# Two-layer hybrid sequence model with gated recurrent mixers and Strassen-style MLPs

A Trainium2 kernel in Tile, and a series of changes to it. Each change is traced through the code, then its result is given.

Weights arrive as 1024-column units; `need` hands them out in the order of `work_order()` and lets `prep` run up to three units ahead, splitting each into a high and a low part so that `mm3` can form a product from three matmuls on the TensorEngine. The first layer of each MLP is computed as 16 pairs of hidden tiles, with seven block products per pair: `APREP` is the order in which operands are prepared, `AOPS` the order in which they are used, and `APOS` maps one to the other. Operands come from two `raw` slots, sums of them take `t3` slots, and the split halves take three `whi` and three `wlo` slots. Results leave PSUM through `U` tiles and `ff_out`, which squares the rectified value and stores it to the DRAM tiles `fd` for the second layer. `ada_gen` is stepped alongside to compute the modulation `mod`; accesses to one tile are ordered by dependency, and slots of a tag are given at first write in code order.

## The inputs

The reference program's inputs, by name, type and shape:

~~~text
x_prompt: float32 [1, 1024, 1024]
x_sample: float32 [8, 1, 1024]
c_prompt: float32 [1, 1024]
c_sample: float32 [8, 1024]
state_hgrn: float32 [1, 8, 4, 128, 128]
state_shortconv: float32 [1, 8, 2, 512]
state_ssm: float32 [1, 8, 32, 64, 128]
state_mconv: float32 [1, 8, 3, 3072]
ada_w: float32 [2, 1024, 6144]
ada_b: float32 [2, 6144]
norm_mix: float32 [2, 1024]
norm_mlp: float32 [2, 1024]
norm_final: float32 [1024]
w_in_even: float32 [1, 1024, 3584]
hgrn_lb: float32 [2, 512]
hgrn_gnorm: float32 [1, 128]
sc_w: float32 [1, 3, 512]
w_out_even: float32 [1, 1024, 1024]
w_in_odd: float32 [1, 1024, 5152]
mconv_w: float32 [1, 4, 3072]
mconv_b: float32 [1, 3072]
dt_bias: float32 [1, 32]
a_log: float32 [1, 32]
d_skip: float32 [1, 32]
m_norm: float32 [1, 2048]
w_out_odd: float32 [1, 2048, 1024]
mlp_w1: float32 [2, 1024, 4096]
mlp_w2: float32 [2, 4096, 1024]
~~~

## The kernel

This version passes the check below. Parts that the changes do not touch are left out, as marked.

~~~python
from contextlib import ExitStack
import concourse.bass as bass
import concourse.tile as tile
from concourse import mybir
from concourse._compat import with_exitstack
F32 = mybir.dt.float32
F32R = mybir.dt.float32r
BF16 = mybir.dt.bfloat16
I32 = mybir.dt.int32
AF = mybir.ActivationFunctionType
ALU = mybir.AluOpType
P = 128
D = 1024
KT = 8
T = 1024
NS = 8
TT = T + NS
EPS = 1e-6
NFF = 32
BLK = ((0, 256, 256), (256, 264, 256), (520, 512, 512), (0, 520, 512))
HALF = (0, 0, 1, 0)
HALF_BLKS = ((0, 1), (2,))
HALF_N = (520, 512)
OFF = (0, 256, 0, 0)
GRP = ((0,), (1,), (2,), (0, 1))
W2 = 524
N2, N3E, N3O, N3M = 8, 14, 6, 8
AHEAD = 3
RATE_A, RATE_B, RATE_E = 0.9, 0.7, 1.0
FLUSH = 1
_V = {}
# ... lines 32 to 36 left out
NV = _n
CM = {"ident": (0, 128), "cmask": (128, 128), "dmask": (256, 128), "sel": (384, 16)}
NCM = 400
# ... lines 40 to 51 left out
def odd_order():
    bcx = lambda i: [("o", 32 + i % 4), ("o", 36 + i % 4)] + [("o", 16 + 4 * (i % 4) + m) for m in range(4)]
    z = lambda i: [("o", 4 * (i % 4) + m) for m in range(4)]
    out = lambda i: [("oo", 4 * (i % 4) + m) for m in range(4)]
    o = [("dt", 0)] + bcx(0)
    for i in range(8):
        if i == 3:
            o += z(3) + out(2) + [("dt", 0)] + bcx(4)
        else:
            o += (bcx(i + 1) if i < 7 else []) + z(i) + (out(i - 1) if i else [])
    return o + out(7)
HX = TT // 2
NPAIR = NFF // 2
LEAD, TAIL = 8, 2
PROD = (1, 6, 7, 5, 2, 4, 3)
ENDS = range(LEAD), range(NPAIR - TAIL, NPAIR)
SPLIT = {p for r in ENDS for p in r}
FRONT = [[(p, q) for p in r for q in (1, 2)] for r in ENDS]
BACK = lambda r, qs=PROD: [(p, q) for p in r for q in qs if p not in SPLIT or q not in (1, 2)]
AREST = (BACK(range(2, NPAIR - TAIL - 2)) + FRONT[1] + BACK(range(NPAIR - TAIL - 2, NPAIR - 1))
         + BACK((NPAIR - 1,), (6, 7, 4, 5, 3)))
AOPS = FRONT[0] + BACK((0, 1), (6, 7)) + BACK((0, 1), (5, 4, 3)) + AREST
APREP = (FRONT[0] + BACK((0,), (6, 7, 4, 3)) + BACK((1,), (6, 7)) + BACK((0, 1), (5,)) + BACK((1,), (4, 3)) + AREST)
APOS = {o: i for i, o in enumerate(APREP)}
def pair_tiles(p):
    return 8 * (p // 4) + p % 4, 8 * (p // 4) + p % 4 + 4
def work_order():
    o = []
    units = unit_order()
    for l in range(2):
        first = units.index((f"w1{l}", 0))
        o += units[:first] if l == 0 else odd_order()
        o += [(f"a{l}", j) for j in range(len(APREP) // 2)]
        for c in range(NFF // 4):
            o += [(f"w2{l}", 4 * c + j) for j in ((2, 3, 0, 1) if c == 0 else range(4))]
    return o
class Background:
    def __init__(self):
        self.gens = []
        self.width, self.rate, self.due = 2, 1.0, 0.0
    def add(self, g, first=False):
        self.gens.insert(0 if first else len(self.gens), g)
        return g
    def step(self, g):
        if next(g, self) is self:
            self.gens.remove(g)
    def tick(self, n=1):
        self.due += n * self.rate
        while self.due >= 1.0:
            self.due -= 1.0
            for g in self.gens[:self.width]:
                self.step(g)
    def drain(self, *which):
        for g in which:
            while g in self.gens:
                self.step(g if self.width == 1 else self.gens[0])
@with_exitstack
def kernel_body(ctx: ExitStack, tc: tile.TileContext, A: dict):
    nc = tc.nc
    V, S, PE = nc.vector, nc.scalar, nc.tensor
    cst = ctx.enter_context(tc.tile_pool(name="cst", bufs=1))
    big = ctx.enter_context(tc.tile_pool(name="big", bufs=1))
    wp = ctx.enter_context(tc.tile_pool(name="wp", bufs=1))
    tp = ctx.enter_context(tc.tile_pool(name="tp", bufs=1))
    dr = ctx.enter_context(tc.tile_pool(name="dr", bufs=1, space=bass.MemoryType.DRAM))
    class Phase:
        pool = ps = None
        n3 = 0
        extra_w = 0
    ph = Phase()
    def phase(ectx, name, n3=0, extra_w=0, nff=2):
        ph.pool = ectx.enter_context(tc.tile_pool(name=name, bufs=1))
        ph.n3, ph.extra_w, ph.nw, ph.nff = n3, extra_w, 0, nff
    def psum(ectx, name, npg=4, npsm=4, npd=0):
        ph.ps = ectx.enter_context(tc.tile_pool(name="ps" + name, bufs=1, space=bass.MemoryType.PSUM))
        ph.npg, ph.npsm, ph.npd = npg, npsm, npd
    def t2(w=W2, dt=F32):
        t = tp.tile([P, W2], dt, name="t2", tag="t2", bufs=N2)
        return t[:, :w]
    def t3(w=W2, dt=F32):
        t = ph.pool.tile([P, W2], dt, name="t3", tag="t3", bufs=ph.n3)
        return t[:, :w]
    def sm(w):
        t = tp.tile([P, 64], F32, name="sm", tag="sm", bufs=6)
        return t[:, :w]
    def pd():
        return ph.ps.tile([P, 2, 512], F32, name="pd", tag="pd", bufs=ph.npd)
    def pg():
        return ph.ps.tile([P, 512], F32, name="pg", tag="pg", bufs=ph.npg)
    def psm():
        if not ph.npsm:
            return ph.ps.tile([P, 2, 512], F32, name="pm", tag="pd", bufs=ph.npd)[:, 0]
        return ph.ps.tile([P, 512], F32, name="psm", tag="psm", bufs=ph.npsm)
    def dma(out, in_):
        nc.sync.dma_start(out=out, in_=in_)
    def dma_aux(out, in_):
        tc.keep_in_program_order(nc.gpsimd.dma_start(out=out, in_=in_))
    bg = Background()
    cv = cst.tile([P, NV], F32, name="cv")
    cm = cst.tile([P, NCM], F32, name="cm")
    ct = cst.tile([P, KT, 32], F32, name="ct")
# ... lines 153 to 155 left out
    def vec(name, i=0, w=1):
        o = _V[name][0]
        return cv[:, o + i:o + i + w]
# ... lines 159 to 162 left out
    ones = cst.tile([P, P], F32, name="ones")
    V.memset(ones, 1.0)
    scanm = cst.tile([P, 512], BF16, name="scanm")
    V.memset(scanm, 1.0)
    V.memset(scanm.rearrange("p (a t) -> p a t", t=64)[:, :, 0:1], 0.0)
    epst = cst.tile([P, 1], F32, name="epst")
    V.memset(epst, EPS)
    def new_x(dt=F32):
        return big.tile([P, KT, TT], dt, name="x", tag="x")
    x = new_x()
    table = [None]
    def act(out, in_, func, **kw):
        if func in (AF.Exp, AF.Ln):
            if table[0] != "le":
                tc.keep_in_program_order(S.preload_act_table_set("natural_log_exp_and_others"))
                table[0] = "le"
        elif func in (AF.Sigmoid, AF.Silu):
            table[0] = func
        S.activation(out, in_, func, **kw)
    mod = cst.tile([P, 96, 9], F32, name="mod")
    act(ct, ct, AF.Silu)
    def ada_gen(l, alloc, rest=None):
        todo = [(12 * l + 4 * g, k) for g in range(3) for k in range(KT)]
        raws = []
        def load():
            if todo:
                i, k = todo.pop(0)
                rs = [alloc(512) for _ in range(4)]
                for j, raw in enumerate(rs):
                    dma(raw, A["ada"][i + j][:, k * 512:k * 512 + 512])
                raws.append(rs)
        load()
        yield
        for g in range(3):
            pt = psm()
            if not raws:
                load()
            for k in range(KT):
                for j, raw in enumerate(raws.pop(0)):
                    PE.matmul(pt[32 * j:32 * j + 32], ct[:, k], raw, start=k == 0, stop=k == KT - 1,
                              tile_position=(0, 32 * j))
                if (g, k) != (rest, KT - 1):
                    load()
                yield
            st = alloc(512)
            S.copy(st, pt)
            pm = psm()
            for q in range(4):
                PE.transpose(pm[:, q * P:q * P + P], st[:, q * P:q * P + P], ident)
            i0 = 48 * l + 16 * g
            V.tensor_add(mod[:, i0:i0 + 16, :].rearrange("p (j q) b -> p j q b", q=4),
                         pm.rearrange("p (q j b) -> p j q b", q=4, j=4)[:, :, :, 0:9],
                         vec("adab", i0, 16).rearrange("p (j q) -> p j q", q=4).unsqueeze(3)
                         .broadcast_to([P, 4, 4, 9]))
            yield
    ada = [iter(())]
    def ada_steps(n):
        for _ in range(n):
            next(ada[0], None)
    def mi(l, comp):
        return l * 48 + comp * 8
    def make_amod(l, comp, nname, a=None, ks=slice(0, KT)):
        if a is None:
            a = cst.tile([P, KT, 9], F32, name="am", tag="am", bufs=2)
        i, n = mi(l, comp) + ks.start, ks.stop - ks.start
        V.tensor_scalar(a[:, ks], mod[:, i:i + n, :], -0.5, -0.5, op0=ALU.mult, op1=ALU.add)
        V.tensor_mul(a[:, ks], a[:, ks], vec(nname, l * 8 + ks.start, n).unsqueeze(2).broadcast_to([P, n, 9]))
        return a
    order = work_order()
    WIDX = {}
    for u in unit_order():
        if u not in WIDX:
            WIDX[u] = len(WIDX)
    wpos = [0]
    units = []
    limit = [0]
    def load_unit(kind, idx):
        raw = wp.tile([P, 1024], F32, name="raw", tag="raw", bufs=2)
        dma(raw, A["W"][WIDX[(kind, idx)]])
        return raw
    asrc = {}
    def operand(l, p, q):
        key = (l, p)
        m1, m2 = pair_tiles(p)
        if key not in asrc:
            r = asrc[key] = {}
            w = load_unit(f"w1{l}", m1)
            a11, a12 = w[:, 0:512], w[:, 512:1024]
            r[1], r[2] = a11, a12
            w = load_unit(f"w1{l}", m2)
            a21, a22 = w[:, 0:512], w[:, 512:1024]
            r[4] = a22
            r[5], r[6] = t3(512), t3(512)
            V.tensor_add(r[5], a21, a22)
            V.tensor_add(r[6], r[5], a11)
            r["a"] = a11, a12, a21, r[6]
        r = asrc[key]
        if q in (7, 3):
            a11, a12, a21, s2 = r["a"]
            r[q] = t3(512)
            V.tensor_add(r[q], *((a11, a21) if q == 7 else (a12, s2)))
        return r.pop(q)
    def prep(kind, idx):
        pool, sfx, n = wp, "", 3
        if ph.extra_w:
            ph.nw += 1
            if ph.nw % (3 + ph.extra_w) < ph.extra_w:
                pool, sfx, n = ph.pool, "x", ph.extra_w
        if (kind[:2], idx) == ("w2", NFF - 1):
            t = big.tile([P, 4160], F32R, name="wx", tag="hB", bufs=2)
            hi, lo = t[:, 0:1024], t[:, 1024:2048]
            raw = load_unit(kind, idx)
            S.copy(hi, raw)
            V.tensor_sub(lo, raw, hi.bitcast(F32))
            return hi, lo
        hi = pool.tile([P, 1024], F32R, name="whi", tag="whi" + sfx, bufs=n)
        lo = pool.tile([P, 1024], F32R, name="wlo", tag="wlo" + sfx, bufs=n)
        if kind[0] == "a":
            l, ops = int(kind[1]), APREP[2 * idx:2 * idx + 2]
            if ops in ([(p, 1), (p, 2)] for p in SPLIT):
                raw = load_unit(f"w1{l}", pair_tiles(ops[0][0])[0])
                S.copy(hi, raw)
                V.tensor_sub(lo, raw, hi.bitcast(F32))
                return hi, lo
            for i in range(2):
                src = operand(l, *ops[i])
                c = slice(512 * i, 512 * i + 512)
                S.copy(hi[:, c], src)
                V.tensor_sub(lo[:, c], src, hi[:, c].bitcast(F32))
            return hi, lo
        raw = load_unit(kind, idx)
        S.copy(hi, raw)
        V.tensor_sub(lo, raw, hi.bitcast(F32))
        return hi, lo
    def need(kind, idx):
        i = wpos[0]
        assert order[i] == (kind, idx), (i, order[i], kind, idx)
        wpos[0] += 1
        if kind[0] != "a":
            ada_steps(1)
        while len(units) <= min(i + AHEAD, max(i, limit[0] - 1)):
            units.append(prep(*order[len(units)]))
        u, units[i] = units[i], None
        return u
    def mm3(pt, trip, first=True, last=True):
        n = len(trip)
        for i, (wh, wl, xh, xl) in enumerate(trip):
            PE.matmul(pt, wh, xh, start=first and i == 0, stop=False)
            PE.matmul(pt, wh, xl, start=False, stop=False)
            PE.matmul(pt, wl, xh, start=False, stop=last and i == n - 1)
    def new_h(hf, tag=None):
        n = HALF_N[hf]
        tag = tag or ("hA", "hB")[hf]
        hh = big.tile([P, KT, n], F32R, name="hh", tag=tag, bufs=2, padded_shape=[P, KT, 520])
        hl = big.tile([P, KT, n], F32R, name="hl", tag=tag, bufs=2, padded_shape=[P, KT, 520])
        return hh, hl
    H = [None, None]
    hgen = {}
    def hsl(k, b):
        n, hf, o = BLK[b][1], HALF[b], OFF[b]
        return H[hf][0][:, k, o:o + n], H[hf][1][:, k, o:o + n]
    def h_trip(unit, b, ks=range(KT)):
        hi, lo = unit
        return [(hi[:, k * P:k * P + P], lo[:, k * P:k * P + P]) + hsl(k, b) for k in ks]
    def gemm_h(unit, b):
        pt = pg()[:, :BLK[b][1]]
        mm3(pt, h_trip(unit, b))
        return pt
    def rms(sq, n):
        out = []
        for o, w in ((0, n),) if n <= 512 else ((0, 256), (256, n - 256)):
            pt = psm()
            PE.matmul(pt[:, :w], ones, sq[:, o:o + w], start=True, stop=True)
            out.append((o, w, pt))
        return out
    def newton(pts, n, cnt, l=None):
        l = t2(n) if l is None else l
        v = t2(n)
        for o, w, pt in pts:
            act(l[:, o:o + w], pt[:, :w], AF.Ln, bias=epst, scale=1.0 / cnt)
            S.activation(v[:, o:o + w], pt[:, :w], AF.Identity, bias=epst, scale=1.0 / cnt)
        act(l, l, AF.Exp, scale=-0.5)
        q = t2(n)
        S.activation(q, l, AF.Square)
        V.tensor_mul(q, q, v)
        V.scalar_tensor_tensor(l, q, 3.0, l, op0=ALU.subtract, op1=ALU.mult)
        return l
    class Norm:
        def __init__(self, b):
            self.b, self.acc, self.prev = b, None, None
        def add(self, m):
            s, n, _ = BLK[self.b]
            if self.acc is None:
                self.acc = t2(n)
                S.activation(self.acc, x[:, m, s:s + n], AF.Square)
            else:
                q = t2(n)
                S.activation(q, x[:, m, s:s + n], AF.Square)
                V.tensor_add(self.acc, self.acc, q)
        def rstd(self, r=None):
            s, n, _ = BLK[self.b]
            return newton(rms(self.acc, n), n, D, r)
        def finish(self, am, shi):
            for _ in self.finish_gen(am, shi):
                pass
        def finish_gen(self, am, shi, r=None):
# ... lines 369 to 373 left out
            for k in range(KT):
                q = t2(npr)
                V.scalar_tensor_tensor(q, x[:, k, s:s + npr], am[:, k, 0:1], r[:, :npr], op0=ALU.mult, op1=ALU.mult)
                hs = hh[:, k, o:o + npr]
# ... lines 378 to 390 left out
    class Resid:
        def __init__(self, gi):
            self.gi = gi
            self.acc = tp.tile([P, KT, NS], F32, name="racc", tag="racc", bufs=2)
            V.memset(self.acc, 0.0)
        def add(self, m, b, pt):
            s, n, npr = BLK[b]
            V.scalar_tensor_tensor(x[:, m, s:s + npr], pt[:, :npr], mod[:, self.gi + m, 0:1], x[:, m, s:s + npr],
                                   op0=ALU.mult, op1=ALU.add)
            if npr < n:
                V.tensor_add(self.acc[:, m, :], pt[:, npr:n], self.acc[:, m, :])
        def fin_sample(self, m):
            V.tensor_mul(self.acc[:, m, :], self.acc[:, m, :], mod[:, self.gi + m, 1:9])
            V.tensor_add(x[:, m, 512:520], x[:, m, 512:520], self.acc[:, m, :])
    def out_tile(ws, srcs, res, m, b):
        n = BLK[b][1]
        pt = pg()
        mm3(pt[:, :n], [w + s(b) for w, s in zip(ws, srcs)])
        res.add(m, b, pt[:, :n])
    def out_seq(ws, srcs, res):
        seq = [(m, b) for m in range(KT) for b in range(3)]
        seq[:6] = [(0, 0), (0, 1), (1, 0), (1, 1), (0, 2), (1, 2)]
        for i, (m, b) in enumerate(seq):
            out_tile(ws(m), srcs, res, m, b)
            if i % 2:
                bg.tick()
    def late(nm, gen):
        for m in range(KT):
            nm.add(m)
            if m % 2:
                yield
        for _ in range(4):
            yield
        yield from gen
    def out_last(ws, srcs, res, grps, last, lazy=()):
        for g in grps:
            nm = Norm(g) if last(g) else None
            for m in range(KT):
                for b in GRP[g]:
                    out_tile(ws(m), srcs, res, m, b)
                if 1 in GRP[g]:
                    res.fin_sample(m)
                if nm and g not in lazy:
                    nm.add(m)
                if g != 0 or m == 1:
# ... lines 436 to 439 left out
    def rows(units):
        return lambda m: [(hi[:, m * P:m * P + P], lo[:, m * P:m * P + P]) for hi, lo in units]
    def quads(units):
        return lambda m: [(units[m // 2][0][:, c:c + P], units[m // 2][1][:, c:c + P])
                          for c in range(m % 2 * P, 1024, 256)]
    FW = 1040
    def new_ff():
        return (ph.pool.tile([P, FW], F32R, name="ffh", tag="ffh", bufs=ph.nff),
                ph.pool.tile([P, FW], F32R, name="ffl", tag="ffl", bufs=ph.nff))
    def ff_src(ff):
        return lambda b: (ff[0][:, BLK[b][0]:BLK[b][0] + BLK[b][1]], ff[1][:, BLK[b][0]:BLK[b][0] + BLK[b][1]])
    def split_to(hi, lo, src):
        S.copy(hi, src)
        V.tensor_sub(lo, src, hi.bitcast(F32))
    M = {}
    xd = dr.tile([P, KT, TT], F32, name="xd")
    def spill(b):
        s, n, _ = BLK[b]
        for k in range(0, KT, 2):
            dma_aux(xd[:, k:k + 2, s:s + n], x[:, k:k + 2, s:s + n])
    def mlp_norm(nm, am, shi, r=None):
        b = nm.b
        s, n, npr = BLK[b]
        if b == 3:
            M["B1"] = [big.tile([P, KT, HX], F32R, name="hh", tag="hA", bufs=2, padded_shape=[P, KT, 520])
# ... lines 465 to 473 left out
        for k in range(KT):
# ... lines 475 to 477 left out
            if b == 3:
                split_to(M["B1"][0][:, k], M["B1"][1][:, k], x[:, k, 0:HX])
            if k % 2:
                yield
    def mlp_sums():
        hs = lambda k, i: x[:, k, i * HX:i * HX + HX]
        Q = [big.tile([P, KT, HX], F32R, name="hh", tag="hB", bufs=2, padded_shape=[P, KT, 520]) for _ in range(2)]
        R = [ph.pool.tile([P, KT, HX], F32R, name="hr", tag="hr", bufs=2, padded_shape=[P, KT, 520]) for _ in range(2)]
# ... lines 486 to 493 left out
        yield
        h2 = lambda k, i: x[:, k:k + 2, i * HX:i * HX + HX]
        o2 = lambda t, k: (t[0][:, k:k + 2], t[1][:, k:k + 2])
        for k in (0, 2):
# ... lines 498 to 504 left out
    def mlp_more_sums():
        hs = lambda k, i: x[:, k, i * HX:i * HX + HX]
        h2 = lambda k, i: x[:, k:k + 2, i * HX:i * HX + HX]
        o2 = lambda t, k: (t[0][:, k:k + 2], t[1][:, k:k + 2])
        Q, R = M["Q"], M["R"]
        for k in (0, 2):
# ... lines 511 to 513 left out
            yield
        ts = [t2(HX) for _ in range(4)]
        for k in range(4):
            V.tensor_sub(ts[k], hs(k, 0), hs(4 + k, 0))
        yield
        X = M["X"] = new_x(F32R)
        M[4] = [(X[:, k, 0:HX], X[:, k, HX:TT]) for k in range(4)]
        for k in range(4):
            split_to(*M[4][k], ts[k])
            if k % 2:
                yield
    def mlp(l, ctx_b, res, last, lorder=(3, 2)):
        nonlocal x
        bg.width = 1
        fd = [dr.tile([P, 2, TT], F32R, name="fd", tag=f"fd{i}") for i in range(NFF)]
        v2 = lambda a: a.rearrange("p (a t) -> p a t", a=2)
        saved, keep, U = {}, {}, {}
        stage = [0]
        def ff_out(m, half, src, sign):
            r = src
            S.activation(r, r, AF.Relu, scale=sign)
            S.activation(r, r, AF.Square)
            if stage[0] is None:
                hi, lo = t2(HX, F32R), t2(HX, F32R)
                split_to(hi, lo, r)
                for i, a in enumerate((hi, lo)):
                    dma_aux(fd[m][:, i, half * HX:half * HX + HX], a)
            else:
                k = 4 + stage[0] % 4
                stage[0] += 1
                hi, lo = (M["X"][:, k, i * HX:i * HX + HX] for i in range(2))
                split_to(hi, lo, r)
                dma_aux(fd[m][:, :, half * HX:half * HX + HX], v2(M["X"][:, k]))
        def product(w, q, pt):
            o, (hi, lo) = w
            for hb in range(2):
                c = slice(hb * HX // 2, (hb + 1) * HX // 2)
                mm3(pt[:, hb, 0:HX // 2], [(hi[:, o + k * P:o + k * P + P], lo[:, o + k * P:o + k * P + P],
                                            M[q][k][0][:, c], M[q][k][1][:, c]) for k in range(4)])
        def load_ff(c):
            pool, tag = ((big, "hA"), (ph.pool, "hr"), (big, "hB"), (ph.pool, "hr"), (big, "hB"), (ph.pool, "hr"),
                         (big, "hA"), (ph.pool, "hr"))[c]
            ffs = [pool.tile([P, 4, FW], F32R, name="ffc", tag=tag, bufs=2) for _ in range(2)]
            yield ffs
            for j in range(4):
                for i in range(2):
                    dma_aux(ffs[i][:, j, 0:TT], fd[4 * c + j][:, i])
                    yield
        def kept(p):
            if p in SPLIT and p not in saved:
                saved[p] = t3(HX)
                dma_aux(saved[p], keep[p])
        e = ctx.enter_context(ExitStack())
        psum(e, f"a{l}", 0, 0, 4)
        ada_steps(3)
        got, ffs = [], None
        for i, (p, q) in enumerate(AOPS):
            n = APOS[p, q]
            while len(got) <= n // 2:
                got.append(need(f"a{l}", len(got)))
            if i == 0:
                stage[0] = None
                bg.drain(hgen.pop(3, None))
                sums = bg.add(mlp_sums())
                bg.step(sums)
            elif i == 2 * LEAD:
                bg.drain(hgen.pop(2), sums)
                sums = bg.add(mlp_more_sums())
            elif i == 2 * LEAD + 4:
                bg.drain(sums)
                stage[0] = 0
            elif p == NPAIR - 1 and q not in (1, 2):
                stage[0] = None
            if q == 6:
                kept(p)
            elif q == 4 and p + 1 in keep:
                kept(p + 1)
            w = 512 * (n % 2), got[n // 2]
            m1, m2 = pair_tiles(p)
            pt = pd()
            product(w, q, pt)
            pv = pt[:, :, 0:HX // 2]
            if q == 1:
                U[p, 1] = t2(HX)
                S.copy(v2(U[p, 1]), pv)
                if p in SPLIT:
                    keep[p] = dr.tile([P, HX], F32, name="kept", tag=f"kept{p}")
                    dma_aux(keep[p], U[p, 1])
            elif q == 6:
                U[p, 1], U[p, 2] = saved.pop(p, U[p, 1]), t2(HX)
                V.tensor_sub(v2(U[p, 2]), v2(U[p, 1]), pv)
            elif q == 7:
                U[p, 3] = t2(HX)
                V.tensor_add(v2(U[p, 3]), pv, v2(U[p, 2]))
            elif q == 5:
                c = t2(HX)
                V.tensor_add(v2(c), pv, v2(U[p, 3]))
                V.tensor_add(v2(U[p, 2]), pv, v2(U[p, 2]))
                ff_out(m2, 1, c, -1.0)
            elif q == 2:
                c = t2(HX) if p in SPLIT else U[p, 1]
                V.tensor_add(v2(c), pv, v2(U[p, 1]))
                ff_out(m1, 0, c, 1.0)
            elif q == 4:
                c = U[p, 3] if p < NPAIR - 1 else t2(HX)
                V.tensor_add(v2(c), pv, v2(U[p, 3]))
                ff_out(m2, 0, c, -1.0)
                if p == NPAIR - 1:
                    x = new_x()
                    for k in (4, 5, 6, 7, 0, 1, 2, 3):
                        dma_aux(x[:, k], xd[:, k])
            else:
                V.tensor_add(v2(U[p, 2]), pv, v2(U[p, 2]))
                ff_out(m1, 1, U[p, 2], 1.0)
            if (p, q) == FRONT[1][-1]:
                ff0 = load_ff(0)
                ffs = next(ff0)
            elif ffs:
                next(ff0, None)
            bg.tick(2)
            if i < 2 * LEAD:
                ada_steps(1)
        e.close()
        psum(ctx_b, f"b{l}", 6, 2)
        NCH = NFF // 4
        for c in range(NCH):
            if c:
                ffs, *_ = load_ff(c)
            srcs = [ff_src((ffs[0][:, j], ffs[1][:, j])) for j in range(4)]
            if c < NCH - 1:
                for j in (2, 3, 0, 1) if c == 0 else range(4):
                    ws = quads({j: need(f"w2{l}", 4 * c + j)})
                    for m in (2 * j, 2 * j + 1):
                        for b in range(3):
                            out_tile(ws(m), srcs, res, m, b)
                            bg.tick()
            else:
                out_last(quads([need(f"w2{l}", 4 * c + j) for j in range(4)]), srcs, res, lorder, last)
    lbt = cst.tile([P, 4], F32, name="lbt")
    lbo = cst.tile([P, 4], F32, name="lbo")
# ... lines 654 to 664 left out
    gnh = cst.tile([P, 1], F32, name="gnh")
    scs = cst.tile([P, 4, NS, 2], F32, name="scs")
    scp_o = cst.tile([P, 4, 2], F32, name="scp_o")
    def unit_gemm(unit, blks, evac):
        for b in blks:
            pt = gemm_h(unit, b)
            evac(b, OFF[b], BLK[b][1], pt)
            bg.tick(BLK[b][2] // 256)
    def hgrn_gen(h, hf, st, carry, ff):
# ... lines 674 to 677 left out
        V.tensor_scalar(f, f, lbo[:, h:h + 1], lbt[:, h:h + 1], op0=ALU.mult, op1=ALU.add)
        k = t3(n)
        V.tensor_scalar(k, f, -1.0, 1.0, op0=ALU.mult, op1=ALU.add)
        if hf == 0:
# ... lines 682 to 685 left out
        B = f[:, :512]
# ... lines 687 to 694 left out
        dec = ee[:, 8:12]
        o = t3(n)
        dm = o[:, :512]
        V.tensor_sub(v8(dm), B8, B8[:, :, 31:32].broadcast_to([P, 8, 64]))
        kd = t3(512)
        act(kd, dm, AF.Exp, scale=-1.0)
        ge = t3(512)
        V.tensor_sub(v8(ge), B8[:, :, 63:64].broadcast_to([P, 8, 64]), B8)
        act(ge, ge, AF.Exp)
        V.tensor_mul(kd, kd, k[:, :512])
        xx = t3(512)
        g4, x4 = v4(ge), v4(xx)
        V.tensor_mul(x4[:, :, 0:64], g4[:, :, 0:64], k4[:, :, 0:64])
# ... lines 708 to 734 left out
        yield
        while "v" not in st:
            yield
        vt = st.pop("v")
# ... lines 739 to 741 left out
        if hf == 0:
            vd = dr.tile([NS, P], F32, name="vd", tag="vd", bufs=2)
# ... lines 744 to 756 left out
        Ss = []
        Sh = t3(512)
        yield
        for sb in range(4):
            Ss.append(carry.get("S"))
            Sn = Sh[:, sb * P:sb * P + P]
            if Ss[-1] is None:
# ... lines 764 to 770 left out
        if hf == 0:
            vb = [t2(512), t2(512)]
            for qq in range(2):
                dma(vb[qq], vd[4 * qq:4 * qq + 4].rearrange("(o b) p -> o (b p)", o=1).broadcast_to([P, 512]))
        yield
        po = psm()
        for sb in range(4):
            c = slice(sb * P, sb * P + P)
            PE.matmul(po[:, c], vn[:, c], at[:, c], start=True, stop=Ss[sb] is None)
            if Ss[sb] is not None:
                PE.matmul(po[:, c], Ss[sb], B[:, c], start=False, stop=True)
        S.copy(o[:, :512], po)
        yield
        if hf == 0:
            stts = []
            for qq in range(2):
                stt = t2(512)
                dma(stt, A["st_hg"][h][:, qq * 512:qq * 512 + 512])
                for bb in range(4):
# ... lines 790 to 792 left out
                    V.scalar_tensor_tensor(stt[:, c], vb[qq][:, c], fs[:, 8 + b:9 + b], stt[:, c],
                                           op0=ALU.mult, op1=ALU.add)
                stts.append(stt)
                yield
            pq = psm()
# ... lines 798 to 802 left out
            S.copy(o[:, 512:520], pq[:, 0:8])
        while "g" not in st:
            yield
        g = st.pop("g")
        t0 = 520 * hf
        sq = t2(n)
        S.activation(sq, o, AF.Square)
        yield
# ... lines 811 to 817 left out
    def head(h, ff):
        carry = {}
        gens = []
        for hf in range(2):
            st = {}
            if hf and h == 0:
                bg.drain(hgen.pop(2))
            def evac(name, func):
# ... lines 826 to 837 left out
            def run(name, kind_idx, func):
                u = need(*kind_idx)
                unit_gemm(u, HALF_BLKS[hf], evac(name, func))
# ... lines 841 to 860 left out
        def ev_c(b, o, n, pt):
            S.copy(cgs[HALF[b]][:, o:o + n], pt)
# ... lines 863 to 891 left out
    def conv_gate(outs, ff):
        def ev(b, o, n, pt):
            s = BLK[b][0]
            c = outs[HALF[b]][:, o:o + n]
            V.tensor_mul(c, pt, c)
            split_to(ff[0][:, s:s + n], ff[1][:, s:s + n], c)
        return ev
# ... lines 899 to 929 left out
    na = cst.tile([P, 1], F32, name="na")
# ... lines 931 to 933 left out
    def dtile(w=136):
        t = ph.pool.tile([P, 136], F32, name="dtr", tag="dtr", bufs=4)
        return t[:, :w]
    def odd_dt(hf, o):
# ... lines 938 to 940 left out
        hs3 = ph.pool.tile([P, 4, P], F32, name="hs3", tag="hs3", bufs=2)
        def ev(b, oo, n, pt):
            r0 = OFF[b] // P
            for rr in range(BLK[b][2] // P):
                r = r0 + rr
                S.activation(raw[32 * r:32 * r + 32, 0:P], pt[32 * r:32 * r + 32, rr * P:rr * P + P], AF.Identity,
                             bias=vec("dtb")[32 * r:32 * r + 32])
            if b == 1:
                S.activation(raw[:, P:nt], pt[:, 256:264], AF.Identity, bias=vec("dtb"))
# ... lines 950 to 968 left out
        csd = dr.tile([P, P], F32, name="csd", tag="csd", bufs=2)
# ... lines 970 to 972 left out
        esd = dr.tile([P, P], F32, name="esd", tag="esd", bufs=2)
        dma(esd, ecs)
        cdd = dr.tile([P, 1], F32, name="cdd", tag="cdd", bufs=2)
# ... lines 976 to 981 left out
        if hf == 0:
            sd = dr.tile([2, 32, NS], F32, name="sd")
# ... lines 984 to 987 left out
            o.dts = ph.pool.tile([P, 2, 16, NS], F32, name="dts")
            for q in range(2):
                sv = sd[q].rearrange("(m h) b -> h m b", h=2)
                for hh in range(2):
                    dma(o.dts[64 * hh:64 * hh + 64, q], sv[hh:hh + 1].broadcast_to([64, 16, NS]))
        def rest():
            yield
            yield
            pt = psm()
            PE.transpose(pt[:, 0:P], dtt[:, 0:P], ident)
            PE.transpose(pt[:, P:2 * P], cs[:, 0:P], ident)
            PE.transpose(pt[:, 2 * P:3 * P], dl, ident)
            o.nat = hs3[:, 0:3]
            V.tensor_copy(o.nat.rearrange("p a t -> p (a t)"), pt[:, 0:3 * P])
# ... lines 1002 to 1027 left out
    def odd_bcx(hf, g, o, before):
        par = 4 * (g % 2)
        n = HALF_N[hf]
        dst = [o.bcz[:, par, 0:n], o.bcz[:, par + 1, 0:n]] + [o.xy[:, par + m, 0:n] for m in range(4)]
        ts = [16 + g, 20 + g] + [4 * g + m for m in range(4)]
        for i in range(6):
            if i == 2:
                before()
            odd_conv(hf, ts[i], need("o", 16 + ts[i]), dst[i])
            silus.append(dst[i])
    silus = []
    def flush_silus():
        for d in silus:
            act(d, d, AF.Silu)
        silus.clear()
    def odd_ssd(hf, g, o):
# ... lines 1044 to 1050 left out
        def load(r):
            hs = 32 * r + 8 * g
            Rs = []
            for q in range(2):
                R = t2(512)
                dma(R, o.csd[hs + 4 * q:hs + 4 * q + 4].rearrange("(o h) t -> o (h t)", o=1).broadcast_to([P, 512]))
                Rs.append(R)
            return Rs
        def load_e(r):
            hs = 32 * r + 8 * g
            if hf == 0 and r == 0:
                return None
            E = t2(512)
            for hh in range(2):
                ev = o.esd[hs:hs + 8].rearrange("(m h) t -> h m t", h=2)[hh:hh + 1]
                dma(E[64 * hh:64 * hh + 64].rearrange("p (m t) -> p m t", t=P), ev.broadcast_to([64, 4, P]))
            return E
# ... lines 1068 to 1081 left out
        for r in range(4):
# ... lines 1083 to 1101 left out
            E = load_e(r)
# ... lines 1103 to 1132 left out
    def alternate(*gs):
        gs = list(gs)
        while gs:
            for g in list(gs):
                if next(g, None_) is None_:
                    gs.remove(g)
                else:
                    yield
    None_ = object()
    def odd_sample(g, o):
        par = 4 * (g % 2)
        ds = []
        for i in range(2):
            d = dr.tile([NS, P], F32, name="bcd", tag="bcd", bufs=4)
# ... lines 1147 to 1150 left out
        dx = tp.tile([P, 4, 16], F32, name="dx", tag="dx", bufs=2)
# ... lines 1152 to 1177 left out
    def odd_z(hf, g, o):
        par = 4 * (g % 2)
        n = HALF_N[hf]
        for m in range(4):
            z = o.bcz[:, (2, 3, 6, 7)[m], 0:n]
            def ev(b, oo, nb, pt):
                S.copy(z[:, oo:oo + nb], pt)
            unit_gemm(need("o", 4 * g + m), HALF_BLKS[hf], ev)
            silus.append(z)
    def odd_norm(hf, g, o, srcs, spare=False):
        par = 4 * (g % 2)
        n = HALF_N[hf]
        acc = None
        for m in range(4):
            y = o.xy[:, par + m, 0:n]
            V.tensor_mul(y, y, o.bcz[:, (2, 3, 6, 7)[m], 0:n])
            q = t2(n)
            S.activation(q, y, AF.Square)
            if acc is None:
# ... lines 1197 to 1205 left out
        if spare:
            fs = [(t3(512, F32R), t2(512, F32R)) for _ in range(4)]
        else:
            fh = [new_ff(), new_ff()]
        yield
        for m in range(4):
# ... lines 1212 to 1218 left out
            def src(b, f=f, f0=f0):
                oo = OFF[b]
                nb = BLK[b][1]
                return f[0][:, f0 + oo:f0 + oo + nb], f[1][:, f0 + oo:f0 + oo + nb]
            srcs.append(src)
            if m == 1:
                yield
    def odd_mixer(res, norm_half, last):
        nonlocal halo, mst, mxs
        halo = ph.pool.tile([P, 24, 3], F32, name="halo")
        mst = ph.pool.tile([P, 3, 24, NS], F32, name="mst")
        mxs = ph.pool.tile([P, 24, NS], F32, name="mxs")
# ... lines 1231 to 1234 left out
        o.mn = cst.tile([P, 16], F32, name="mn")
        V.tensor_scalar(o.mn, vec("mnorm", 0, 16), -0.5, None, op0=ALU.mult)
        Sp = ph.pool.tile([P, 4, 512], F32, name="ssd_state")
        o.S = [Sp[:, g] for g in range(4)]
        o.xy = big.tile([P, 8, 520], F32, name="xy", tag="hB", bufs=2)
        o.bcz = big.tile([P, 8, 520], F32, name="bcz", tag="hB", bufs=2)
# ... lines 1241 to 1249 left out
            def before():
                if i >= 2:
                    norm(i - 2)
                    bg.drain(ng[i - 2])
# ... lines 1254 to 1258 left out
        def z(i):
            if i >= 1:
                norm(i - 1)
            odd_z(i // 4, i % 4, oh[i // 4])
        def norm(i, spare=False):
            if ng[i] is None:
                bg.drain(ssd[i])
                flush_silus()
                ng[i] = bg.add(odd_norm(i // 4, i % 4, oh[i // 4], srcs[i], spare), True)
                bg.step(ng[i])
                bg.step(ng[i])
        def out(i):
# ... lines 1271 to 1273 left out
            for j in range(4):
                ws = quads({j: need("oo", 4 * (i % 4) + j)})
                for m in (2 * j, 2 * j + 1):
                    for b in blks:
# ... lines 1278 to 1318 left out
    def upto(name):
        ends = {"even": [k for k, u in enumerate(order) if u[0] == "eo"][-1] + 1,
                "mlp0": [k for k, u in enumerate(order) if u[0] == "w20"][-1] + 1,
                "odd": [k for k, u in enumerate(order) if u[0] == "oo"][-1] + 1, "mlp1": len(order)}
        limit[0] = ends[name]
    state = {}
    with ExitStack() as e:
# ... lines 1326 to 1328 left out
        def load_x(g):
            c = slice(BLK[g][0], BLK[g][0] + BLK[g][1])
            for q in range(2):
                dma(x[:, 4 * q:4 * q + 4, c], A["xT"][:, 4 * q:4 * q + 4, c])
        ada[0] = ada_gen(0, t3)
        load_x(3)
        nm = Norm(3)
# ... lines 1336 to 1338 left out
        H[0], H[1] = new_h(0), new_h(1)
        ada_steps(KT + 2)
        am = make_amod(0, 1, "nmix")
        for _ in nm.finish_gen(am, mi(0, 0), r):
            pass
        def second():
            load_x(2)
            nm = Norm(2)
            for m in range(KT):
                nm.add(m)
                if m % 2:
                    yield
            yield from nm.finish_gen(am, mi(0, 0))
        hgen[2] = bg.add(second())
        def to_mlp0(b):
            def gen(nm):
                if b == 3:
                    state["am"] = make_amod(0, 4, "nmlp")
                spill(b)
                yield from mlp_norm(nm, state["am"], mi(0, 3))
            return gen
        even_mixer(Resid(mi(0, 2)), to_mlp0)
        ada_steps(99)
    def to_odd(b):
        def gen(nm):
            state["am1"] = make_amod(1, 1, "nmix")
            H[0] = new_h(0)
            yield from nm.finish_gen(state["am1"], mi(1, 0))
        return gen if b == 3 else None
    with ExitStack() as e:
        phase(e, "mlp0", n3=N3M)
        upto("mlp0")
        ada[0] = ada_gen(1, lambda w: t2(w) if ph.npg else t3(w), 1)
        mlp(0, e, Resid(mi(0, 5)), to_odd)
        ada_steps(99)
        bg.drain(*bg.gens)
    def half_norm(b, hf, tag, amod, comp):
        r = []
        def sums():
            if state.get(amod) is None:
                state[amod] = make_amod(1, 4, "nmlp")
            nm = Norm(b)
            for m in range(KT):
                nm.add(m)
                if m % 2:
                    yield
            r.append(nm)
            r.append(nm.rstd(ph.pool.tile([P, W2], F32, name="rh", tag="rh", bufs=1)[:, :BLK[b][1]]))
        def finish():
            if comp:
                spill(b)
                yield
                yield from mlp_norm(r[0], state[amod], mi(1, comp), r[1])
            else:
                H[hf] = new_h(hf, tag)
                yield from r[0].finish_gen(state[amod], mi(1, comp), r[1])
        return sums, finish
    def to_mlp1(nm):
        spill(2)
        hgen[2] = bg.add(mlp_norm(nm, state["am2"], mi(1, 3)))
# ... lines 1399 to 1404 left out
    nf = cst.tile([P, KT], F32, name="nf")
    V.tensor_scalar(nf, vec("nfin", 0, 8), -0.5, None, op0=ALU.mult)
    def to_out(nm):
        s, n, _ = BLK[nm.b]
        r = nm.rstd()
        yield
        for m in range(KT):
            y = x[:, m, s:s + n]
            V.scalar_tensor_tensor(y, y, nf[:, m:m + 1], r, op0=ALU.mult, op1=ALU.mult)
            if m % 2:
                dma(A["o_y"][m - 1:m + 1, :, s:s + n].rearrange("m p t -> p m t"), x[:, m - 1:m + 1, s:s + n])
                yield
# ... lines 1417 to 1421 left out
_OUTS = {"o_y": (KT, P, TT), "o_hgp": (4, P, P), "o_hgs": (4, P, NS * P), "o_scp": (P, 4, 2), "o_scs": (P, 4, NS, 2),
         "o_ssp": (4, P, 512), "o_sss": (16, P, NS * P), "o_mcp": (P, 24, 3), "o_mcs": (P, 3, 24, NS)}
def pack(inputs):
    import numpy as np
    I = {k: np.asarray(v) for k, v in inputs.items()}
# ... lines 1427 to 1434 left out
    aw = I["ada_w"]
    out["ada"] = f(aw.reshape(2, KT, P, 12, 512).transpose(0, 3, 2, 1, 4).reshape(24, P, KT * 512))
    ch = lambda a: a.reshape(-1, P).T
    cols = {"adab": ch(I["ada_b"]), "nmix": ch(I["norm_mix"]), "nmlp": ch(I["norm_mlp"]), "nfin": ch(I["norm_final"]),
            "lb": ch(I["hgrn_lb"]), "gn": ch(I["hgrn_gnorm"]), "scw": ch(I["sc_w"]), "mcw": ch(I["mconv_w"]),
            "mcb": ch(I["mconv_b"]), "mnorm": ch(I["m_norm"]), "dtb": np.tile(I["dt_bias"][0], 4)[:, None],
            "alog": np.tile(I["a_log"][0], 4)[:, None],
# ... lines 1442 to 1454 left out
    dtw = np.tile(wo[:, 5120:5152], (1, 4))
# ... lines 1456 to 1463 left out
    W = np.empty((len(seen), P, 1024), np.float32)
    for n, (kind, idx) in enumerate(seen):
        W[n] = get[kind](idx)
    out["W"] = W
    out["st_hg"] = f(I["state_hgrn"][0].transpose(1, 2, 0, 3).reshape(4, P, NS * P))
# ... lines 1469 to 1486 left out
def kernel(**inputs):
# ... lines 1488 to 1494 left out
    for name, a in arrays.items():
        aps[name] = nc.dram_tensor(name, a.shape, _mybir.dt.from_np(a.dtype), kind="ExternalInput").ap()
    for name, shape in _OUTS.items():
        aps[name] = nc.dram_tensor(name, shape, _mybir.dt.float32, kind="ExternalOutput").ap()
# ... lines 1499 to 1503 left out
~~~

## The check

Each version is built for the chip and then run in the instruction-level simulator with its race detector on. The run must end, and the outputs must be finite and agree with the reference within bounds. A version can fail by a data race (a PSUM bank conflict among them), a semaphore race, a deadlock, NaN or inf, wrong values, a read of memory that it has not written, or a refusal by the build. The simulator fills memory that was never written with NaN and refuses most reads of bytes that still belong to an earlier tile. Tile gives a tile its slot at its first write; tiles of one tag take their slots in the order in which the code first writes them, while other ready work may be reordered; a deadlock over slots is found when the kernel is built.

## Change 1, to the kernel above

~~~diff
--- before.py
+++ after.py
@@ -278,7 +278,7 @@
         hi = pool.tile([P, 1024], F32R, name="whi", tag="whi" + sfx, bufs=n)
         lo = pool.tile([P, 1024], F32R, name="wlo", tag="wlo" + sfx, bufs=n)
         if kind[0] == "a":
-            l, ops = int(kind[1]), APREP[2 * idx:2 * idx + 2]
+            l, ops = int(kind[1]), AOPS[2 * idx:2 * idx + 2]
             if ops in ([(p, 1), (p, 2)] for p in SPLIT):
                 raw = load_unit(f"w1{l}", pair_tiles(ops[0][0])[0])
                 S.copy(hi, raw)
~~~

The change makes prep choose the two operands of each first-layer MLP unit from AOPS instead of APREP, while mlp still looks units up through APOS. Two things are to be checked: whether the half of got[n // 2] that product reads holds the operand of (p, q), and whether operand finishes reading a pair's raw tiles before load_unit needs their two slots for another pair.

`AOPS` and `APREP` agree up to index 17 and from index 23 on. At 18 to 22 `AOPS` has (1,6), (1,7), (0,5), (0,4), (0,3), where `APREP` has (0,4), (0,3), (1,6), (1,7), (0,5). `n = APOS[p, q]` still follows `APREP`: for (0,4) it is 18, and `product` reads the first half of `got[9]`, into which `prep` now puts the operand of (1,6). Five products would use the wrong weights, but that shows only when the kernel runs.

`raw` has `bufs=2`. In unit 8, (0,6) and (0,7), `operand` loads both tiles of pair 0. Unit 9 starts with (1,6), whose `load_unit` needs a slot. Pair 0's second tile is still to be read for (0,4) in unit 10, its first for `r[3]` of (0,3) in unit 11.

Unit 10's `whi` is first written after unit 9's, which copies a sum of pair 1. That `r[3]` is a `t3` tile, first written after pair 1's `r[5]`. Both reads therefore wait for pair 1's loads, and those wait for a slot that only these reads free. The build ends in this circle, before any value is computed.

Verdict: it deadlocks.

Result: the version deadlocked.

~~~text
DeadlockException: Deadlock detected!
Tile racc_21367 (needed by I-21368, InstMemset from kernel.py::395) is waiting for a slot of tag 'racc' (without tag= or offset=, a tile's tag is its name) of pool 'tp' (bufs=2); all of that tag's slots are held by racc_12562, racc_5046.
Tile raw_5777 (needed by I-5778, InstDMACopy from kernel.py::146) is waiting for a slot of tag 'raw' (without tag= or offset=, a tile's tag is its name) of pool 'wp' (bufs=2); all of that tag's slots are held by raw_5673, raw_5675.
If the tiles on a line above must be live at the same time, raise bufs= for their tag or give some of them another tag.
  line 1499, in kernel: with _tile.TileContext(nc) as tc:
~~~

## Change 2, to the kernel above

~~~diff
--- before.py
+++ after.py
@@ -68,7 +68,7 @@
 SPLIT = {p for r in ENDS for p in r}
 FRONT = [[(p, q) for p in r for q in (1, 2)] for r in ENDS]
 BACK = lambda r, qs=PROD: [(p, q) for p in r for q in qs if p not in SPLIT or q not in (1, 2)]
-AREST = (BACK(range(2, NPAIR - TAIL - 2)) + FRONT[1] + BACK(range(NPAIR - TAIL - 2, NPAIR - 1))
+AREST = (BACK(range(2, NPAIR - TAIL - 1)) + FRONT[1] + BACK(range(NPAIR - TAIL - 1, NPAIR - 1))
          + BACK((NPAIR - 1,), (6, 7, 4, 5, 3)))
 AOPS = FRONT[0] + BACK((0, 1), (6, 7)) + BACK((0, 1), (5, 4, 3)) + AREST
 APREP = (FRONT[0] + BACK((0,), (6, 7, 4, 3)) + BACK((1,), (6, 7)) + BACK((0, 1), (5,)) + BACK((1,), (4, 3)) + AREST)
@@ -615,9 +615,8 @@
                 V.tensor_add(v2(c), pv, v2(U[p, 1]))
                 ff_out(m1, 0, c, 1.0)
             elif q == 4:
-                c = U[p, 3] if p < NPAIR - 1 else t2(HX)
-                V.tensor_add(v2(c), pv, v2(U[p, 3]))
-                ff_out(m2, 0, c, -1.0)
+                V.tensor_add(v2(U[p, 3]), pv, v2(U[p, 3]))
+                ff_out(m2, 0, U[p, 3], -1.0)
                 if p == NPAIR - 1:
                     x = new_x()
                     for k in (4, 5, 6, 7, 0, 1, 2, 3):
~~~

The change moves FRONT[1] one pair later in AREST and makes product 4 add into U[p, 3] in place for every pair. Two things are to be checked: whether U[p, 3] still holds the sum that product 5 reads for pair NPAIR - 1, and whether FRONT[1] begins at an even index of APREP, so that prep's SPLIT test matches its units.

For pair 15 `AREST` ends in `BACK((NPAIR - 1,), (6, 7, 4, 5, 3))`, so product 4 precedes product 5. Product 4 now adds into `U[15, 3]`, and `ff_out` rectifies and squares that tile in place; product 5 would then add squared activations. This is a fault of values, which needs a run to appear.

`FRONT[1]` follows 26 entries and `BACK(range(2, NPAIR - TAIL - 1))`, which has 6 × 5 + 5 × 7 = 65. It starts at index 91, which is odd. Unit 45 is (12,3), (14,1) and unit 46 is (14,2), (15,1); neither matches the SPLIT test, so both go through `operand`.

For (14,1) `operand` loads pair 14's two tiles into the two `raw` slots. For (15,1) `load_unit` needs one of them. Both are still to be read by the add that makes `r[7]` for (14,7) at index 103. That `r[7]` is a `t3` tile, first written after pair 15's `r[5]`, which is the sum of halves of a tile not yet loaded. The load waits for the add and the add for the load, so the build deadlocks before any product runs.

Verdict: it deadlocks.

Result: the version deadlocked.

~~~text
DeadlockException: Deadlock detected!
Tile racc_21366 (needed by I-21367, InstMemset from kernel.py::395) is waiting for a slot of tag 'racc' (without tag= or offset=, a tile's tag is its name) of pool 'tp' (bufs=2); all of that tag's slots are held by racc_12561, racc_5046.
Tile raw_8438 (needed by I-8439, InstDMACopy from kernel.py::146) is waiting for a slot of tag 'raw' (without tag= or offset=, a tile's tag is its name) of pool 'wp' (bufs=2); all of that tag's slots are held by raw_8370, raw_8372.
If the tiles on a line above must be live at the same time, raise bufs= for their tag or give some of them another tag.
  line 1498, in kernel: with _tile.TileContext(nc) as tc:
~~~

## Change 3, to the kernel above

~~~diff
--- before.py
+++ after.py
@@ -565,12 +565,11 @@
                 dma_aux(saved[p], keep[p])
         e = ctx.enter_context(ExitStack())
         psum(e, f"a{l}", 0, 0, 4)
-        ada_steps(3)
-        got, ffs = [], None
+        ada_steps(2)
+        cur = ffs = None
         for i, (p, q) in enumerate(AOPS):
-            n = APOS[p, q]
-            while len(got) <= n // 2:
-                got.append(need(f"a{l}", len(got)))
+            if i % 2 == 0:
+                cur = need(f"a{l}", i // 2)
             if i == 0:
                 stage[0] = None
                 bg.drain(hgen.pop(3, None))
@@ -588,7 +587,7 @@
                 kept(p)
             elif q == 4 and p + 1 in keep:
                 kept(p + 1)
-            w = 512 * (n % 2), got[n // 2]
+            w = (512 * (i % 2), cur)
             m1, m2 = pair_tiles(p)
             pt = pd()
             product(w, q, pt)
~~~

The change makes mlp take one unit for every two entries of AOPS, indexed by i instead of APOS, and lowers the opening ada_steps from 3 to 2. Two things are to be checked: whether the unit prep built from APREP holds, at position i, the operand of AOPS[i], and whether ada_gen has finished reading its pt by the time e.close() releases that PSUM pool.

`product` now takes half `i % 2` of unit `i // 2`, and `prep` fills that half with the operand of `APREP[i]`. At i = 18 to 22 `AOPS` names (1,6), (1,7), (0,5), (0,4), (0,3); `APREP` holds (0,4), (0,3), (1,6), (1,7), (0,5). At i = 18 `product` therefore multiplies `M[6]` by `a22` of pair 0, and `U[1, 2]` and then `U[1, 3]` are wrong. Products 5, 4 and 3 of pair 0 take other products' operands as well. Every `ff_out` of pairs 0 and 1 from products 5, 4 and 3, six half tiles, stores wrong hidden values, and the second layer adds them into `x`.

`ada_gen` yields once after its first load and nine times per group, eight for `k` and one after the evacuation. Two opening steps and sixteen in the loop make 18 = 1 + 9 + 8. `S.copy(st, pt)` of group 1 is left to the next step, in the first `need` of a `w2` unit, after `e.close()`. That read outlives its pool; it feeds only layer 1's `mod`. The exchanged operands come earlier, from i = 18 on, and spoil layer 0.

Verdict: it gives wrong values.

Result: the version gave wrong values.

~~~text
output 0 (1, 1024, 1024): relative error 1.123e+00 (under 2e-2 is asked for); farthest at (0, 295, 822): 53.789188385009766 for -46.66270446777344
output 1 (8, 1, 1024): relative error 1.057e+00 (under 2e-2 is asked for); farthest at (6, 0, 425): 8.978166580200195 for -46.04713821411133
output 2 (1, 1, 4, 128, 128): relative error 2.161e-06 (under 2e-2 is asked for); farthest at (0, 0, 0, 12, 27): -1.6477859020233154 for -1.6477972269058228
output 3 (1, 8, 4, 128, 128): relative error 5.967e-07 (under 2e-2 is asked for); farthest at (0, 0, 1, 26, 1): -0.958033561706543 for -0.9580284357070923
output 4 (1, 1, 2, 512): relative error 7.727e-07 (under 2e-2 is asked for); farthest at (0, 0, 0, 145): -2.6449434757232666 for -2.6449482440948486
[cut]
~~~

## Change 4, to the kernel above

~~~diff
--- before.py
+++ after.py
@@ -615,9 +615,8 @@
                 V.tensor_add(v2(c), pv, v2(U[p, 1]))
                 ff_out(m1, 0, c, 1.0)
             elif q == 4:
-                c = U[p, 3] if p < NPAIR - 1 else t2(HX)
-                V.tensor_add(v2(c), pv, v2(U[p, 3]))
-                ff_out(m2, 0, c, -1.0)
+                V.tensor_add(v2(U[p, 3]), pv, v2(U[p, 3]))
+                ff_out(m2, 0, U[p, 3], -1.0)
                 if p == NPAIR - 1:
                     x = new_x()
                     for k in (4, 5, 6, 7, 0, 1, 2, 3):
@@ -1368,7 +1367,7 @@
     with ExitStack() as e:
         phase(e, "mlp0", n3=N3M)
         upto("mlp0")
-        ada[0] = ada_gen(1, lambda w: t2(w) if ph.npg else t3(w), 1)
+        ada[0] = ada_gen(1, lambda w: t2(w) if ph.npg else t3(w))
         mlp(0, e, Resid(mi(0, 5)), to_odd)
         ada_steps(99)
         bg.drain(*bg.gens)
~~~

The change makes product 4 add into U[p, 3] in place for every pair, and drops the rest argument of the second ada_gen, so its last group's first load comes earlier. Two things are to be checked: whether U[p, 3] still holds the sum that product 5 reads for pair NPAIR - 1, and whether operand and kept can proceed with the t3 slots that those raw tiles leave.

Pair 15 is used in the order (6, 7, 4, 5, 3). Product 7 writes a sum s into `U[15, 3]`. Product 4 now adds into that tile, and `ff_out` takes it as `r` and runs Relu with scale -1.0 and then Square in place. The Trainium skill's "ScalarE: Activation LUTs" gives func(scale * in + bias), so the tile ends as relu(-(s + product 4))². Product 5 comes next and executes `V.tensor_add(v2(c), pv, v2(U[p, 3]))`, which depends on that Square and reads its result where s is wanted. All other pairs run 5 before 4, so there the old sum is dead. `pair_tiles(15)` is (27, 31): half 1 of hidden tile 31, columns 516 to 1031, is stored wrong in both layers.

Three opening steps and sixteen in the loop make 19. The 18th, at i = 14, now loads four `t3` tiles that stay until the first `w2` unit, leaving four of `N3M` = 8. `operand` needs at most `r[5]`, `r[6]`, `r[7]` beside one `saved` tile from `kept`, or `r[5]` of pair 0 beside those three of pair 1, or `r[3]` beside the next pair's `r[5]` and `r[6]` and one `saved`. That fits, so the kernel runs through and delivers the wrong tile 31.

Verdict: it gives wrong values.

Result: the version gave wrong values.

~~~text
output 0 (1, 1024, 1024): relative error 3.149e-01 (under 2e-2 is asked for); farthest at (0, 693, 822): 4.626797676086426 for 53.470584869384766
output 1 (8, 1, 1024): relative error 2.806e-01 (under 2e-2 is asked for); farthest at (5, 0, 788): 6.904073238372803 for -11.736329078674316
output 2 (1, 1, 4, 128, 128): relative error 2.161e-06 (under 2e-2 is asked for); farthest at (0, 0, 0, 12, 27): -1.6477859020233154 for -1.6477972269058228
output 3 (1, 8, 4, 128, 128): relative error 5.967e-07 (under 2e-2 is asked for); farthest at (0, 0, 1, 26, 1): -0.958033561706543 for -0.9580284357070923
output 4 (1, 1, 2, 512): relative error 7.727e-07 (under 2e-2 is asked for); farthest at (0, 0, 0, 145): -2.6449434757232666 for -2.6449482440948486
[cut]
~~~

## Change 5, to the kernel above

~~~diff
--- before.py
+++ after.py
@@ -195,14 +195,11 @@
         yield
         for g in range(3):
             pt = psm()
-            if not raws:
-                load()
             for k in range(KT):
                 for j, raw in enumerate(raws.pop(0)):
                     PE.matmul(pt[32 * j:32 * j + 32], ct[:, k], raw, start=k == 0, stop=k == KT - 1,
                               tile_position=(0, 32 * j))
-                if (g, k) != (rest, KT - 1):
-                    load()
+                load()
                 yield
             st = alloc(512)
             S.copy(st, pt)
@@ -242,7 +239,8 @@
         return raw
     asrc = {}
     def operand(l, p, q):
-        key = (l, p)
+        lead = p in SPLIT and q in (1, 2)
+        key = (l, p, lead)
         m1, m2 = pair_tiles(p)
         if key not in asrc:
             r = asrc[key] = {}
~~~

The change makes ada_gen call load() after every step, whatever rest says, and adds a lead flag to the asrc key in operand. Two things are to be checked: whether the t3 slots left while the last group's first four raw tiles wait suffice for operand and kept, and whether all products of a pair that reach operand still find one asrc entry.

Three opening steps and sixteen in the loop make 19. The 18th, at i = 14, now loads four `t3` tiles that stay until the first `w2` unit. Four of `N3M` = 8 slots remain. At that load they hold `r[5]` of pair 0 and `r[5]`, `r[6]`, `r[7]` of pair 1. `r[7]` goes with unit 10's copies, which wait only for (7,1) and (7,2) to free a `whi`; `st`, `saved[0]` and `r[3]` of pair 1 can use its slot in turn. Pair 2's sums need pair 1's `raw` tiles read, hence unit 12 copied; then `r[5]`, `r[6]`, `r[7]` and `saved[1]` make four. Where a unit straddles two pairs, `r[3]`, the next pair's `r[5]` and `r[6]`, and one `saved` make four.

`lead` is true only for a SPLIT pair with q 1 or 2. `BACK` drops those entries, and `FRONT` places them at indices 0 to 15 and 84 to 87, whole units for which `prep` returns before calling `operand`. Every call has `lead` False, so each pair keeps one entry and `operand` loads its tiles once. `raws` holds one set at each step, so the dropped `if not raws:` guarded nothing.

Verdict: it passes the check.

Result: the version passed the check.

## Change 6, to the kernel above

~~~diff
--- before.py
+++ after.py
@@ -68,11 +68,8 @@
 SPLIT = {p for r in ENDS for p in r}
 FRONT = [[(p, q) for p in r for q in (1, 2)] for r in ENDS]
 BACK = lambda r, qs=PROD: [(p, q) for p in r for q in qs if p not in SPLIT or q not in (1, 2)]
-AREST = (BACK(range(2, NPAIR - TAIL - 2)) + FRONT[1] + BACK(range(NPAIR - TAIL - 2, NPAIR - 1))
-         + BACK((NPAIR - 1,), (6, 7, 4, 5, 3)))
-AOPS = FRONT[0] + BACK((0, 1), (6, 7)) + BACK((0, 1), (5, 4, 3)) + AREST
-APREP = (FRONT[0] + BACK((0,), (6, 7, 4, 3)) + BACK((1,), (6, 7)) + BACK((0, 1), (5,)) + BACK((1,), (4, 3)) + AREST)
-APOS = {o: i for i, o in enumerate(APREP)}
+AOPS = (FRONT[0] + BACK((0, 1), (6, 7)) + BACK((0, 1), (5, 4, 3)) + BACK(range(2, NPAIR - TAIL - 1)) + FRONT[1]
+        + BACK(range(NPAIR - TAIL - 1, NPAIR - 1)) + BACK((NPAIR - 1,), (6, 7, 4, 5, 3)))
 def pair_tiles(p):
     return 8 * (p // 4) + p % 4, 8 * (p // 4) + p % 4 + 4
 def work_order():
@@ -81,7 +78,7 @@
     for l in range(2):
         first = units.index((f"w1{l}", 0))
         o += units[:first] if l == 0 else odd_order()
-        o += [(f"a{l}", j) for j in range(len(APREP) // 2)]
+        o += [(f"a{l}", j) for j in range(len(AOPS) // 2)]
         for c in range(NFF // 4):
             o += [(f"w2{l}", 4 * c + j) for j in ((2, 3, 0, 1) if c == 0 else range(4))]
     return o
@@ -278,7 +275,7 @@
         hi = pool.tile([P, 1024], F32R, name="whi", tag="whi" + sfx, bufs=n)
         lo = pool.tile([P, 1024], F32R, name="wlo", tag="wlo" + sfx, bufs=n)
         if kind[0] == "a":
-            l, ops = int(kind[1]), APREP[2 * idx:2 * idx + 2]
+            l, ops = int(kind[1]), AOPS[2 * idx:2 * idx + 2]
             if ops in ([(p, 1), (p, 2)] for p in SPLIT):
                 raw = load_unit(f"w1{l}", pair_tiles(ops[0][0])[0])
                 S.copy(hi, raw)
@@ -566,11 +563,10 @@
         e = ctx.enter_context(ExitStack())
         psum(e, f"a{l}", 0, 0, 4)
         ada_steps(3)
-        got, ffs = [], None
+        cur = ffs = None
         for i, (p, q) in enumerate(AOPS):
-            n = APOS[p, q]
-            while len(got) <= n // 2:
-                got.append(need(f"a{l}", len(got)))
+            if i % 2 == 0:
+                cur = need(f"a{l}", i // 2)
             if i == 0:
                 stage[0] = None
                 bg.drain(hgen.pop(3, None))
@@ -588,7 +584,7 @@
                 kept(p)
             elif q == 4 and p + 1 in keep:
                 kept(p + 1)
-            w = 512 * (n % 2), got[n // 2]
+            w = (512 * (i % 2), cur)
             m1, m2 = pair_tiles(p)
             pt = pd()
             product(w, q, pt)
@@ -615,9 +611,8 @@
                 V.tensor_add(v2(c), pv, v2(U[p, 1]))
                 ff_out(m1, 0, c, 1.0)
             elif q == 4:
-                c = U[p, 3] if p < NPAIR - 1 else t2(HX)
-                V.tensor_add(v2(c), pv, v2(U[p, 3]))
-                ff_out(m2, 0, c, -1.0)
+                V.tensor_add(v2(U[p, 3]), pv, v2(U[p, 3]))
+                ff_out(m2, 0, U[p, 3], -1.0)
                 if p == NPAIR - 1:
                     x = new_x()
                     for k in (4, 5, 6, 7, 0, 1, 2, 3):
~~~

The change replaces APREP and APOS with a single AOPS order for preparing and using units, moves FRONT[1] one pair later, and makes product 4 add into U[p, 3] in place. Two things are to be checked: whether operand finishes reading each pair's raw tiles before load_unit needs their two slots, and whether U[p, 3] still holds the sum product 5 reads for pair NPAIR - 1.

Preparation and use now share `AOPS`, so half `i % 2` of unit `i // 2` is the right operand. Its indices 16 to 22 are (0,6), (0,7), (1,6), (1,7), (0,5), (0,4), (0,3). In unit 8 `operand` loads pair 0's two tiles into `raw`, which has `bufs=2`. Unit 9 begins with (1,6), and `load_unit` asks for a third slot. Pair 0's second tile is still owed to the copy of `a22` for (0,4) in unit 10, its first to the add of `a12` for (0,3) in unit 11.

Neither read can go ahead. Unit 10's `whi` is first written after unit 9's, which copies pair 1's `r[6]`; the tile for (0,3) is a `t3`, first written after pair 1's `r[5]`. Both sums need pair 1's loads, which wait for those reads. The build deadlocks there.

For pair 15 product 4 precedes product 5 and `ff_out` squares `U[15, 3]` in place, so product 5 would read a spoiled sum. `FRONT[1]` also starts at odd index 91, sending pairs 14 and 15 through `operand` together. Both come later: the first needs a run, the second lies beyond unit 9.

Verdict: it deadlocks.

Result: the version deadlocked.

~~~text
DeadlockException: Deadlock detected!
Tile racc_21366 (needed by I-21367, InstMemset from kernel.py::392) is waiting for a slot of tag 'racc' (without tag= or offset=, a tile's tag is its name) of pool 'tp' (bufs=2); all of that tag's slots are held by racc_12561, racc_5046.
Tile raw_5777 (needed by I-5778, InstDMACopy from kernel.py::143) is waiting for a slot of tag 'raw' (without tag= or offset=, a tile's tag is its name) of pool 'wp' (bufs=2); all of that tag's slots are held by raw_5673, raw_5675.
If the tiles on a line above must be live at the same time, raise bufs= for their tag or give some of them another tag.
  line 1494, in kernel: with _tile.TileContext(nc) as tc:
~~~
